# A change to a kernel

A Trainium2 kernel in Tile. Each change is traced through the code before it is run; then its result is given, and at the end why.

## The inputs

From the reference program:

~~~python
D_MODEL = 1024
BATCH = 1
SEQ = 512
DEPTH = 2
N_MIXERS = 2
HEAD_DIM = 128
N_MAIN_HEADS = 12
N_MEM_HEADS = 4
N_MEM = 256
INNER = (N_MAIN_HEADS + N_MEM_HEADS) * HEAD_DIM
MAIN_W = N_MAIN_HEADS * HEAD_DIM
MEM_W = N_MEM_HEADS * HEAD_DIM
RET_KEY_DIM = HEAD_DIM // 2
BLOCK_Q = 128
RET_CHUNK = 128
ROPE_BASE = 10000.0
EPS = 1e-6
NEG = -1e30
FOX_IN = 3 * MAIN_W + N_MAIN_HEADS + MEM_W + INNER
RET_IN = 2 * N_MAIN_HEADS * RET_KEY_DIM + MAIN_W + MEM_W + INNER
N_FOX = len(range(0, DEPTH, N_MIXERS))
N_RET = len(range(1, DEPTH, N_MIXERS))
DEPTH_2 = 1
CHUNK = 64
CONV_A_GROUPS = 8
CONV_A_GROUP_DIM = D_MODEL // 16
CONV_A_DIM = CONV_A_GROUPS * CONV_A_GROUP_DIM
CONV_A_WIDTH = 3
DN_HEADS = 4
DN_HEAD_DIM = D_MODEL // 8
DN_DIM = DN_HEADS * DN_HEAD_DIM
DN_CONV_WIDTH = 4
MIX_DIM = CONV_A_DIM + DN_DIM
IN_PROJ_DIM = 3 * CONV_A_DIM + 4 * DN_DIM + 2 * DN_HEADS
N_GROUPS = 4
EXPERTS_PER_GROUP = 8
N_EXPERTS = N_GROUPS * EXPERTS_PER_GROUP
TOP_K = 2
def setup_inputs(seed=0):
    out = dict(first_inputs(seed))
    for name, value in second_inputs(seed + 1).items():
        if name != "x":
            out[name + "_2"] = value
    return out
def setup_inputs(seed=0):
    import zlib
    import numpy as np
    out = dict(_drawn_inputs(seed))
    spreads = {}
    factors = {'mem_norm_g': 6.966}
    for name, (base, spread) in spreads.items():
        noise = np.random.default_rng([zlib.crc32(name.encode()), seed]).standard_normal(out[name].shape)
        drawn = base * np.exp(spread * noise) if base else spread * noise
        out[name] = __import__('jax').numpy.asarray(drawn.astype(out[name].dtype))
    for name, factor in factors.items():
        out[name] = (out[name] * factor).astype(out[name].dtype)
    return out
~~~

## The kernel

This version passes the check below. Parts that the changes do not touch are left out, as marked.

~~~python
import math
from contextlib import ExitStack
import numpy as np
import concourse.bass as bass
import concourse.tile as tile
from concourse import mybir
from concourse.bass import ds
F32 = mybir.dt.float32
F32R = mybir.dt.float32r
I32 = mybir.dt.int32
U32 = mybir.dt.uint32
BF16 = mybir.dt.bfloat16
# ... lines 13 to 15 left out
AX = mybir.AxisListType
PSUM = bass.MemoryType.PSUM
DRAM = bass.MemoryType.DRAM
P = 128
S = 512
NT = S // P
D = 1024
KD = D // P
NMEM = 256
NH = 12
NMH = 4
MAIN = NH * P
INNER = (NH + NMH) * P
EPS = 1e-6
NE = 32
FF = 512
CAP = 56
RT = 64
OCT = 8 * CAP
NPAIR = NE // 2
SLOTS = NE * CAP
MAXOV = 18
DN_ORDER = "f0 f1 z0 a0 s0 f2 a1 s1 f3 z1 a2 s2 a3 s3 z2 z3"
NWA = 12
NWB = 4
SCRATCH = 512
BIG = 2.0 ** 26
# ... lines 43 to 49 stand in the diff
SB = 32
CA = ["ident", "negpos"]
CM = ["iota", "ustrict", "eend", "pcol", "ucol"]
CR = ["cosf", "sinf", "dt", "xi", "zeta", "gc", "hm"]
CD = ["uincl", "lneg", "uneg", "ym"]
DNC = (("k", 2048), ("q", 1536), ("v", 2560))
LB = 16
LANES = S // LB
PLANE = P * P + P
def constants():
    i = np.arange(P)
    c = {}
    c["ident"] = np.eye(P)
    c["negpos"] = np.where(i[None, :] <= i[:, None], 0.0, 1e30)
    c["iota"] = np.broadcast_to(i[None, :], (P, P))
    half = 32
    inv = (1.0 / (np.float32(10000.0) ** (np.arange(half, dtype=np.float32) / np.float32(half)))).astype(np.float32)
    ang = (np.arange(S, dtype=np.float32)[:, None] * inv[None, :]).astype(np.float32).astype(np.float64)
    cos = np.cos(ang).astype(np.float32).reshape(NT, P, half).transpose(1, 0, 2)
    sin = np.sin(ang).astype(np.float32).reshape(NT, P, half).transpose(1, 0, 2)
# ... lines 70 to 79 left out
    c["zeta"] = zeta.T * 0.125
# ... lines 81 to 85 left out
    c["eend"] = np.broadcast_to(np.tile(CAP * (np.arange(NE) + 1.0), NT)[None, :], (P, NT * NE))
    e = np.arange(NE)[None, :]
# ... lines 88 to 92 left out
    c["uincl"] = (i[:, None] <= i[None, :]).astype(float)
    c["ustrict"] = (i[:, None] < i[None, :]).astype(float)
    c["lneg"] = np.where(i[None, :] < i[:, None], 0.0, 1e30)
    c["uneg"] = np.where(i[:, None] <= i[None, :], 0.0, -1e30)
    def lev(b):
        r, q = i[:, None], i[None, :]
        return ((r // (2 * b) == q // (2 * b)) & (r % (2 * b) >= b) & (q % (2 * b) < b)).astype(float)
    c["ym"] = lev(LB).T[:, i % (2 * LB) >= LB]
# ... lines 101 to 114 left out
class Model:
# ... lines 116 to 122 left out
    def pool(self, name, bufs=1, space=None, stack=None, side=None):
# ... lines 124 to 129 left out
    def mm(self, o, l, r, start, stop):
        self.pe.matmul(o, l, r, start=start, stop=stop)
    def tr(self, o, i):
        n = i.shape[0]
        b = i.base_partition() if callable(getattr(i, "base_partition", None)) else 0
        self.pe.transpose(o, i, self.ident[b:b + n, b:b + n])
# ... lines 136 to 139 left out
        V = eng or self.nc.vector
# ... lines 141 to 144 left out
        V.tensor_scalar(out=w, in0=v, scalar1=scale * BIG, scalar2=eps * BIG, op0=ALU.mult, op1=ALU.add)
# ... lines 146 to 150 left out
        yield V.tensor_scalar(out=r.bitcast(I32), in0=w.bitcast(I32), scalar1=-0.5, scalar2=1597463007.0,
                              op0=ALU.mult, op1=ALU.add)
# ... lines 153 to 205 left out
    def split_a(self, pool, src, tag, shape, scale=1.0, h=None, l=None):
# ... lines 207 to 211 left out
        if isinstance(scale, float) and scale == 1.0:
            self.last = nc.vector.tensor_tensor(l, src, h.bitcast(F32), op=ALU.subtract)
# ... lines 214 to 229 left out
    def att(self):
        return self.patt.tile([P, 512], F32, tag="att", name="att")
    def trp(self):
        return self.ptr.tile([P, 512], F32, tag="att", name="trp")
    def proj_T(self, w, hs, n=S, m=P, ps=None, cut=None):
# ... lines 235 to 238 left out
        sl = slice(0, n) if cut is None else slice(cut * n // 2, (cut + 1) * n // 2)
        for k in range(kd):
            self.mm(ps[:m, sl], H[:, k, :], hH[:, k, sl], k == 0, False)
            self.mm(ps[:m, sl], H[:, k, :], hL[:, k, sl], False, False)
            self.mm(ps[:m, sl], L[:, k, :], hH[:, k, sl], False, k == kd - 1)
        return ps
    def proj_few(self, pool, src, c0, m, hs, cuts=1, between=None):
        nc = self.nc
        hH, hL = hs
        raw = pool.tile([P, KD, c0 + m], F32, tag="fewr", name="fewr")
        w = pool.tile([P, KD, 64], F32R, tag="few", name="few")
# ... lines 250 to 254 left out
        for c in range(cuts):
            sl = slice(c * S // cuts, (c + 1) * S // cuts)
            for k in range(KD):
                if k:
                    self.mm(ps[:32, sl], w[:, k, 0:32], hL[:, k, sl], False, False)
                self.mm(ps[:64, sl], w[:, k, :], hH[:, k, sl], k == 0, k == KD - 1)
                if not k:
                    self.mm(ps[:32, sl], w[:, k, 0:32], hL[:, k, sl], False, False)
# ... lines 263 to 265 left out
    def proj_tok(self, ps, w, hs, t):
        hH, hL = hs
        m = KD // len(w)
        for k in range(KD):
# ... lines 270 to 273 left out
            self.mm(ps, b, H[:, k % m, :], False, k == KD - 1)
    def load_vecs(self, names):
        nc, A = self.nc, self.A
        src = {"fg": A["ffn_norm_g_2"][0].rearrange("(k p) -> k p", p=P),
# ... lines 278 to 285 left out
               "mx": A["mix_norm_g_2"][0].rearrange("(k p) -> k p", p=P)}
# ... lines 287 to 295 left out
        ps = self.trp()
        self.tr(ps[:, :n], v)
        nc.vector.tensor_copy(vt, ps[:, :n])
    def square(self, x, o):
        j = self.junkp.tile([P, D], BF16, tag=self.junkt, name="junk")
        self.nc.scalar.activation(j[:, :x.shape[1]], x, AF.Square, accum_out=o)
    def gain(self, pool, row, tag="gb"):
        gb = pool.tile([P, D], F32, tag=tag, name=tag)
        self.nc.sync.dma_start(gb, row.to_broadcast([P, D]))
# ... lines 305 to 309 left out
    def to_feat(self, x, t, hs, g=None):
        for q in range(2):
            ps = self.att() if t % 2 else self.trp()
# ... lines 313 to 321 left out
    def norm_rows(self, x, xg, t, g, hs):
# ... lines 323 to 325 left out
        r = self.rsqrt(self.sm, ss, "rs", 1.0 / D, EPS)
        self.scaled(xg, x, r)
        self.to_feat(xg, t, hs, g)
    def last_tiles(self):
        return [self.hp.tile([P, D], F32, tag=f"xl{n}", name="xl") for n in range(2)]
    def norm_steps(self, pool, g, hs):
        nc = self.nc
        xg = [pool.tile([P, D], F32, tag=f"xs{t}", name="xs") for t in range(2)] + self.last_tiles()
        ss = [pool.tile([P, 2], F32, tag=f"ss{t}", name="ss") for t in range(NT)]
        def step(t, nh):
            self.square(self.x[:, t, nh * 512:(nh + 1) * 512], ss[t][:, nh:nh + 1])
            if nh:
                a = self.sm.tile([P, 1], F32, tag="ss", name="ssa")
                nc.vector.tensor_tensor(a, ss[t][:, 0:1], ss[t][:, 1:2], op=ALU.add)
                self.scaled(xg[t], self.x[:, t, :], self.rsqrt(self.sm, a, "rs", 1.0 / D, EPS))
        return step, lambda t: self.to_feat(xg[t], t, hs, g)
    def norm2_steps(self, pool, gf, g2, hs):
        nc = self.nc
        V, G = nc.vector, nc.gpsimd
        xg = [pool.tile([P, D], F32, tag=f"xs{t}", name="xs") for t in range(2)] + self.last_tiles()
        ss = [pool.tile([P, 2, 2], F32, tag=f"ss{t}", name="ss") for t in range(NT)]
        s1 = self.sm.tile([P, NT], F32, tag="s1", bufs=1, name="s1")
        def step(t, nh):
            sl = slice(nh * 512, (nh + 1) * 512)
            x = self.x[:, t, sl]
            G.tensor_tensor(xg[t][:, sl], x, gf[:, sl], op=ALU.mult)
            self.square(x, ss[t][:, 0, nh:nh + 1])
            self.square(xg[t][:, sl], ss[t][:, 1, nh:nh + 1])
            if nh:
# ... lines 355 to 360 left out
                self.scaled(x, x, self.rsqrt(self.sm, w, "rs", 1.0 / D, EPS * EPS))
        def feat(t):
            self.to_feat(self.x[:, t, :], t, hs, g2)
            if t % 2:
                r = self.rsqrt(self.sm, s1[:, t - 1:t + 1], f"rx{t}", 1.0 / D, EPS)
# ... lines 366 to 368 left out
    def run(self):
# ... lines 370 to 378 left out
        self.ident = self.cst.tile([P, P], F32, tag="ident", name="ident")
        self.x = self.cst.tile([P, NT, D], F32, tag="x", name="x")
# ... lines 381 to 383 left out
        self.hs = (self.hp.tile([P, KD, S], F32R, tag="hH", name="hH"),
                   self.hp.tile([P, KD, S], F32R, tag="hL", name="hL"))
# ... lines 386 to 391 left out
        m1 = ExitStack()
        xp = self.pool("xs0", 1, stack=m1)
        self.mp = self.pool("mp", 1, stack=m1)
        mem = self.mp.tile([P, 2, D], F32, tag="mem", name="mem")
# ... lines 396 to 399 left out
        nc.sync.dma_start(self.ident, A["ca"][:, 0:P])
# ... lines 401 to 403 left out
        memT = (self.mp.tile([P, KD, NMEM], F32R, tag="mH", name="mH"),
                self.mp.tile([P, KD, NMEM], F32R, tag="mL", name="mL"))
        r = []
        for t in range(2):
# ... lines 408 to 414 left out
            r.append(self.rsqrt(self.mp, a, f"mr{t}", 1.0 / D, EPS))
# ... lines 416 to 423 left out
        self.load_vecs(["fg", "cw", "aw", "ag", "dg", "ng1", "fn", "mx"])
        nc.vector.tensor_tensor(self.vec["fn"], self.vec["fn"], self.vec["mx"], op=ALU.mult)
        nc.sync.dma_start(self.hm64, A["cr"][:, self.off["hm"][0]:self.off["hm"][0] + 2])
        gen = self.mem_kv(1, memT, kv1, r, rb)
        for t in range(NT):
            next(gen)
            xg = xp.tile([P, D], F32, tag="xg", bufs=XB, name="xg")
# ... lines 431 to 434 left out
        m1.close()
# ... lines 436 to 465 left out
        V, SC = nc.vector, nc.scalar
# ... lines 467 to 508 left out
    def fox(self):
        nc, A = self.nc, self.A
        V, SC, G = nc.vector, nc.scalar, nc.gpsimd
# ... lines 512 to 524 left out
        V.tensor_scalar(out=ab, in0=xf, scalar1=-1.0, scalar2=None, op0=ALU.mult)
        V.tensor_tensor(ab, ab, xf, op=ALU.max)
        SC.activation(ab, ab, AF.Exp, scale=-1.0)
        SC.activation(ab, ab, AF.Ln, bias=1.0)
        V.scalar_tensor_tensor(out=xf, in0=xf, scalar=0.0, in1=ab, op0=ALU.min, op1=ALU.subtract)
        V.tensor_tensor_scan(ab, self.ones_row(cp), xf, initial=0.0, op0=ALU.mult, op1=ALU.add)
# ... lines 531 to 534 left out
        wk = self.pool("foxw", 2, stack=st)
# ... lines 536 to 538 left out
        for pr in range(8):
# ... lines 540 to 549 left out
            if pr < 6:
                for j in range(2):
                    ps = self.proj_T(self.piece(Wr[:, :, MAIN + c0 + j * P:MAIN + c0 + (j + 1) * P]), self.hs)
                    k0 = wk.tile([P, P], F32, tag=f"k{j}f", bufs=1, name="k0")
# ... lines 554 to 593 left out
        V, SC, G = nc.vector, nc.scalar, nc.gpsimd
# ... lines 595 to 636 left out
    def pair(pool, h, l, bufs=1):
# ... lines 638 to 645 left out
        V, SC = nc.vector, nc.scalar
# ... lines 647 to 676 left out
    def out_proj(self, W, h0, heads, steps=None):
# ... lines 678 to 680 left out
        def mms(ps, t, kq, w, f, e):
            H, L = w
            for k in range(2):
                a, b = heads[kq * 2 + k]
                a, b = a[:, t * P:(t + 1) * P], b[:, t * P:(t + 1) * P]
                self.mm(ps, a, H[:, k, :], f and k == 0, False)
                self.mm(ps, a, L[:, k, :], False, False)
                self.mm(ps, b, H[:, k, :], False, e and k == 1)
# ... lines 689 to 696 left out
        for nh in range(2):
            ts = range(2 if steps else NT)
# ... lines 699 to 717 left out
    def out_router(self, W, heads):
        nc, A, rp = self.nc, self.A, self.rp
        V, SC = nc.vector, nc.scalar
# ... lines 721 to 726 left out
        self.lgg = rp.tile([P, NT, 8], F32, tag="lgg", name="lgg")
        nc.gpsimd.memset(self.lgg, -3e38)
        self.lge = rp.tile([P, NT, NE], F32, tag="lge", name="lge")
# ... lines 730 to 732 left out
        iota = self.const(cm, "iota")
# ... lines 734 to 737 left out
        V.tensor_scalar(out=self.ioh[:, P:], in0=iota[:, :OCT // 2 - P], scalar1=float(P), scalar2=None, op0=ALU.add)
        rt = rp.tile([P, 2 * P], F32, tag="rt", name="rt")
        self.eend = rt[:, 0:P]
        self.onesb, self.ustb = (rt[:, (2 + n) * 64:(3 + n) * 64].bitcast(BF16) for n in range(2))
        self.e64b = rp.tile([1, P], BF16, tag="e64b", name="e64b")
# ... lines 743 to 746 left out
        V.tensor_scalar(out=self.e64b, in0=self.eend[0:1, :], scalar1=float(-CAP), scalar2=None, op0=ALU.add)
# ... lines 748 to 785 left out
        def mms(ps, t, kq, w, f, e):
            H, L = w
            for k in range(2):
                a, b = heads[kq * 2 + k]
                a, b = a[:, t * P:(t + 1) * P], b[:, t * P:(t + 1) * P]
                self.mm(ps, a, H[:, k, :], f and k == 0, False)
                self.mm(ps, a, L[:, k, :], False, False)
                self.mm(ps, b, H[:, k, :], False, e and k == 1)
# ... lines 794 to 822 left out
        V, SC, G = nc.vector, nc.scalar, nc.gpsimd
        st = ExitStack()
        wk = self.pool("retw", 1, stack=st)
# ... lines 826 to 898 left out
    def ret_pair(self, wk, pr, rot, v, dT, xi, zeta, gc):
        nc = self.nc
        V, SC, G = nc.vector, nc.scalar, nc.gpsimd
# ... lines 902 to 946 left out
        for j in range(2):
# ... lines 948 to 952 left out
            V.tensor_tensor(on[:, :, j, :], po[j].rearrange("p (g n) -> p g n", g=4),
                            r[:, :, None].to_broadcast([P, 4, P]), op=ALU.mult)
        return on
    def dn(self):
        nc, A = self.nc, self.A
        V, SC, G = nc.vector, nc.scalar, nc.gpsimd
        st = ExitStack()
        cp = self.pool("dnc", 1, stack=st, side="right")
        wk = self.pool("dnw", 1, stack=st, side="right")
# ... lines 962 to 966 left out
        db = cp.tile([P, 4], F32, tag="dtb", name="dtb")
        nc.sync.dma_start(al, A["dn_a_log_2"].to_broadcast([P, 4]))
        nc.sync.dma_start(db, A["dn_dt_bias_2"].to_broadcast([P, 4]))
        pre = {}
        def first():
# ... lines 972 to 976 left out
        ps = self.proj_few(cp, Wr[:, :, 3488:3592], 96, 8, self.hs, cuts=2, between=first)
# ... lines 978 to 982 left out
        pt = self.trp()
# ... lines 984 to 986 left out
        def small(n):
            return cp.tile([P, NT, 4], F32, tag=n, name=n)
        beta, x, u, gg, Gc, eG, nbG, hb = (small(n) for n in ("beta", "sx", "su", "gg", "Gc", "eG", "nbG", "hb"))
        SC.activation(beta, bv[:, :, 0:4], AF.Tanh, scale=0.5)
        V.tensor_scalar(out=beta, in0=beta, scalar1=0.5, scalar2=0.5, op0=ALU.mult, op1=ALU.add)
        V.tensor_scalar(out=hb, in0=beta, scalar1=0.5, scalar2=None, op0=ALU.mult)
        V.tensor_tensor(x, bv[:, :, 4:8], db[:, None, :].to_broadcast([P, NT, 4]), op=ALU.add)
        V.tensor_scalar(out=u, in0=x, scalar1=-1.0, scalar2=None, op0=ALU.mult)
        V.tensor_tensor(u, u, x, op=ALU.max)
        SC.activation(u, u, AF.Exp, scale=-1.0)
        SC.activation(u, u, AF.Ln, bias=1.0)
        V.scalar_tensor_tensor(out=u.rearrange("p t h -> p (t h)"), in0=x.rearrange("p t h -> p (t h)"), scalar=0.0,
                               in1=u.rearrange("p t h -> p (t h)"), op0=ALU.max, op1=ALU.add)
        SC.activation(al, al, AF.Exp)
        V.tensor_scalar(out=al, in0=al, scalar1=-1.0, scalar2=None, op0=ALU.mult)
        V.tensor_tensor(gg, u, al[:, None, :].to_broadcast([P, NT, 4]), op=ALU.mult)
        pg = self.trp()
        self.mm(pg[:, :16], C["uincl"], gg.rearrange("p t h -> p (t h)"), True, True)
        V.tensor_copy(Gc.rearrange("p t h -> p (t h)"), pg[:, :16])
        pg = self.trp()
        self.tr(pg[:16, :P], Gc.rearrange("p t h -> p (t h)"))
        gt = cp.tile([16, P], F32, tag="gt", name="gt")
        V.tensor_copy(gt, pg[:16, :P])
# ... lines 1010 to 1012 left out
        V.scalar_tensor_tensor(out=nbG.rearrange("p t h -> p (t h)"), in0=beta.rearrange("p t h -> p (t h)"),
                               scalar=-1.0, in1=eG.rearrange("p t h -> p (t h)"), op0=ALU.mult, op1=ALU.mult)
        sc = dict(beta=beta, hb=hb, Gc=Gc, eG=eG, nbG=nbG)
# ... lines 1016 to 1022 left out
        gens = [self.dn_head(wk, h, Wr, C, sc, None if h else pre) for h in range(4)]
# ... lines 1024 to 1048 left out
    def lane_inverse(self, wk, A, XX):
        nc, Q = self.nc, self.nc.sync
        V = nc.vector
# ... lines 1052 to 1056 left out
        X = x[:, 0]
        V.tensor_scalar(out=X, in0=a, scalar1=-1.0, scalar2=None, op0=ALU.mult)
        V.memset(X.rearrange("p i n -> p (i n)")[:, 0:LB * LB:LB + 1], 1.0)
        for j in range(1, LB - 1):
            n = LB - 1 - j
            t = tm[:, :n * j].rearrange("p (i n) -> p i n", n=j)
            V.tensor_tensor(t, a[:, j + 1:, j:j + 1].to_broadcast([LANES, n, j]),
                            X[:, j:j + 1, 0:j].to_broadcast([LANES, n, j]), op=ALU.mult)
            V.tensor_tensor(X[:, j + 1:, 0:j], X[:, j + 1:, 0:j], t, op=ALU.subtract)
        Q.dma_start(self.lanes(self.ldx), X)
        V.tensor_copy(x[:, 1], X.rearrange("p i n -> p n i"))
# ... lines 1068 to 1077 left out
    def short_conv(self, wk, ct, Wr, C):
        nc = self.nc
        V, SC, G = nc.vector, nc.scalar, nc.gpsimd
        pss = []
        for i in (2, 0, 1):
            pss.append(self.proj_T(self.piece(Wr[:, :, i * 512 + ct * P:i * 512 + (ct + 1) * P]), self.hs))
        c = wk.tile([P, S], F32, tag="cs", bufs=2, name="cs")
        SC.activation(c, pss[0], AF.Copy)
        aw = self.vec["aw"]
        V.tensor_tensor(c, pss[1], c, op=ALU.mult)
        y = self.conv(wk, c, 3, lambda j: aw[:, j * 4 + ct:j * 4 + ct + 1])
        V.tensor_tensor(y, y, pss[2], op=ALU.mult)
        sq = wk.tile([P, S], F32, tag="cs", bufs=2, name="csq")
        SC.activation(sq, y, AF.Square)
        ps = self.trp()
# ... lines 1093 to 1095 left out
        V.tensor_reduce(ss, ps.rearrange("p (g n) -> p g n", n=64), axis=AX.X, op=ALU.add)
        r = self.rsqrt(self.sm, ss, "sc", 1.0 / 64, EPS)
        pb = self.trp()
        for t in range(NT):
            rb = wk.tile([P, 2, 64], F32, tag="rb", bufs=2, name="rb")
            V.tensor_copy(rb, r[:, t * 2:t * 2 + 2, None].to_broadcast([P, 2, 64]))
            self.tr(pb[:, t * P:(t + 1) * P], rb.rearrange("p g n -> p (g n)"))
        o = wk.tile([P, S], F32, tag="cs", bufs=2, name="ot")
        V.scalar_tensor_tensor(out=o, in0=pb, scalar=self.vec["ag"][:, ct:ct + 1], in1=y, op0=ALU.mult, op1=ALU.mult)
        return self.split_a(self.op, o, "o", [P, S])
    def dn_head(self, wk, h, Wr, C, sc, pre):
        nc = self.nc
        V, SC, G = nc.vector, nc.scalar, nc.gpsimd
        cw = self.vec["cw"]
        B4 = [P, NT, P]
        def T4(tag, bufs=1):
# ... lines 1112 to 1114 left out
        def bc(a):
            return a.to_broadcast(B4)
        def per_tok(a):
            return a[:, :, None].to_broadcast(B4)
        def bmat(m):
            return m[:, None, :].to_broadcast(B4)
# ... lines 1121 to 1123 left out
        for n, (nm, c0) in enumerate(DNC):
# ... lines 1125 to 1134 left out
            pt = self.att() if nm != "v" else self.trp()
            for t in range(NT):
                self.tr(pt[:, t * P:(t + 1) * P], s[:, t * P:(t + 1) * P])
            if nm == "v":
                V.tensor_tensor(vb, v4(pt), per_tok(sc["hb"][:, :, h]), op=ALU.mult)
# ... lines 1140 to 1143 left out
            u = float(P) if nm == "q" else 1.0
            r = self.rsqrt(self.sm, ss[:, n * NT:(n + 1) * NT], "dr", u, 4 * EPS * u)
            V.tensor_tensor(Kh if nm == "k" else Qh, v4(pt), per_tok(r), op=ALU.mult)
        Gh = sc["Gc"][:, :, h]
        gb = T4("gb")
        nc.sync.dma_start(gb, self.gd[:, h:h + 1, :].rearrange("t h n -> h t n").to_broadcast(B4))
        tmp = T4("dtmp", 2)
        V.tensor_tensor(tmp, gb, per_tok(Gh), op=ALU.subtract)
# ... lines 1152 to 1161 left out
        def trans(dst, src):
            p = self.trp()
# ... lines 1164 to 1167 left out
        pA = self.att()
# ... lines 1169 to 1171 left out
        for t in range(NT):
            V.scalar_tensor_tensor(out=A[:, t, :], in0=v4(pA)[:, t, :], scalar=sc["beta"][:, t, h:h + 1],
                                   in1=E[:, t, :], op0=ALU.mult, op1=ALU.mult)
        XX = wk.tile([P, 2 * NT, P], F32, tag="XX", bufs=2, name="XX")
        self.lane_inverse(wk, A, XX)
        X, XT = XX[:, :NT, :], XX[:, NT:, :]
        trans(QT, Qh)
        pI = self.att()
        for t in range(NT):
            self.mm(pI[:, t * P:(t + 1) * P], KT[:, t, :], QT[:, t, :], True, True)
        V.tensor_tensor(ET, v4(pI), ET, op=ALU.mult)
# ... lines 1183 to 1185 left out
        for s in range(4, 7):
# ... lines 1187 to 1193 left out
            if b >= SB:
                Y, pY, px, pt = T4("Y", 2), self.att(), None, self.att()
# ... lines 1196 to 1203 left out
                for t in range(NT):
                    for i, j, e in bl:
                        self.mm(pt[i:j, t * b:(t + 1) * b], X[i:j, t, i:j], Y[i:j, t, :b], True, True)
                if s < 6:
                    px = self.att()
                    i, j, e = bl[0]
                    for t in range(NT):
                        self.mm(px[j:e, t * b:(t + 1) * b], Y[i:j, t, :b], X[i:j, t, i:j], True, True)
                    V.tensor_tensor(X[j:e, :, i:j], X[j:e, :, i:j], pv(px, j, e), op=ALU.subtract)
# ... lines 1213 to 1217 left out
            pY = self.att()
# ... lines 1219 to 1221 left out
            V.tensor_tensor(cols(Y, 1), pY[:, :256].rearrange("p (t q r) -> p t q r", t=NT, r=b),
                            m[:, None].to_broadcast([P, NT, 64 // b, b]), op=ALU.mult)
            pt = self.att()
            for t in range(NT):
                self.mm(pt[:, t * 64:(t + 1) * 64], X[:, t, :], cols(Y, 1)[:, t], True, True)
            px = self.att()
            for i in (0, 32, 64):
                for t in range(NT):
                    self.mm(px[i:i + 2 * b, t * b:(t + 1) * b], Y[i:i + 2 * b, t, i:i + 2 * b],
                            X[i:i + 2 * b, t, i:i + b], True, True)
                V.tensor_tensor(X[i:i + 2 * b, :, i:i + b], X[i:i + 2 * b, :, i:i + b],
# ... lines 1233 to 1237 left out
        for t in range(NT):
            r = vb[:, t, :]
            if t:
                pk = self.trp()
                self.mm(pk[:, :P], KT[:, t, :], St, True, True)
                V.scalar_tensor_tensor(out=r, in0=pk[:, :P], scalar=sc["nbG"][:, t, h:h + 1], in1=r,
                                       op0=ALU.mult, op1=ALU.add)
            pv = self.trp()
# ... lines 1246 to 1248 left out
            po = self.att()
# ... lines 1250 to 1252 left out
            if t < NT - 1:
                pS = self.trp()
# ... lines 1255 to 1263 left out
            if t:
                V.scalar_tensor_tensor(out=on[:, t, :], in0=po[:, P:2 * P], scalar=sc["eG"][:, t, h:h + 1],
# ... lines 1266 to 1272 left out
        po = self.att()
# ... lines 1274 to 1276 left out
    def moe(self, psd):
        nc, A = self.nc, self.A
        V, SC, G = nc.vector, nc.scalar, nc.gpsimd
# ... lines 1280 to 1283 left out
        wk = self.pool("mwk", 1, stack=st)
        self.wk = wk
        self.junkp, self.junkt = wk, "mhT"
        blks = []
        octs = [dict(base=float(q * OCT), n=OCT) for q in range(NPAIR // 4)]
        for p in range(NPAIR):
# ... lines 1290 to 1293 left out
            cols = [min((p % 4 * 2 + j) * CAP, OCT - RT) for j in range(2)]
            blks.append(dict(pair=p, oct=octs[p // 4], cols=cols, w=w, n=2, cut=p == NPAIR - 1))
        nb = NPAIR
        self.oct0 = octs[0]
        self.route(mc)
        for q in octs:
            q["dest"] = self.dest
        psd.close()
        self.pg = self.pool("pg", 2, PSUM)
        self.pd = self.pool("pd", 1, PSUM)
# ... lines 1304 to 1306 left out
        blks[0]["first"] = True
        ov = []
        for p in range(nb):
            more = p + 1 < nb
            def sums():
                if p:
                    self.combine(blks[p - 1], [(t, n) for n in range(2) for t in range(NT)])
                self.slots(blks[p], self.last)
                if more and p % 4 == 3:
                    self.build_S(octs[p // 4 + 1], self.last)
# ... lines 1317 to 1326 left out
            if more:
# ... lines 1328 to 1331 left out
                self.gates(blks[p + 1], self.last)
# ... lines 1333 to 1335 left out
                if not p:
                    ov.extend(self.spill(mc, self.last))
# ... lines 1338 to 1340 left out
            else:
                self.down(blks[p], 0, lambda: self.act_T(blks[p], 1, "S3"))
        wd = blks[-1]["w"]["d", 1].rearrange("(p k) n -> p k n", k=4)
        wx = [self.wtile().rearrange("p (k n) -> p k n", k=2) for _ in range(2)]
        for n in range(2):
            for k in range(2):
                c = slice(n * 512, (n + 1) * 512)
                nc.sync.dma_start(wx[k][:, :, c], wd[:, 2 * k:2 * k + 2, c])
        gb = self.wtile()[:, 0:D]
        nc.sync.dma_start(gb, A["final_norm_g_2"][None, :].to_broadcast([P, D]))
        ot = [self.wtile().rearrange("p (t d) -> p t d", t=2) for _ in range(2)]
        self.final2(TAIL, gb, ot, blks[-1], wx)
        self.overflow(mc, wk, gb, ot, *ov)
    def route(self, mc):
        nc = self.nc
        V, SC = nc.vector, nc.scalar
        wk = self.wk
        cnt = [0, 0]
        def T(n, tag=None):
            cnt[0] += 1
            if n == NE:
                cnt[1] += 1
                i = cnt[1] + 1
                return sc[i // 4 + 1][:, i % 4 * P:(i % 4 + 1) * P].rearrange("p (t n) -> p t n", t=NT)
            return wk.tile([P, NT, n], F32, tag=tag or f"r{cnt[0]}", name=f"r{cnt[0]}")
        def b(a, n):
# ... lines 1367 to 1416 stand in the diff
        r = gx[:, :, 3:4]
        rr = self.rsqrt(self.sm, self.ss4, "rm", 1.0 / D, EPS, G)
        G.tensor_copy(r[:, :, 0], rr)
        dg, dx = T(4), T(NE)
        d2, ng, nm, gs = T(1), T(1), T(1), T(2)
        gp, sm = gs[:, :, 0:1], gs[:, :, 1:2]
        for n, m in ((ng, gm), (nm, m1)):
            G.tensor_tensor(n, m, r, op=ALU.mult)
            G.tensor_scalar(out=n, in0=n, scalar1=-1.0, scalar2=None, op0=ALU.mult)
        G.tensor_tensor(d2, m2, m1, op=ALU.subtract)
        G.tensor_tensor(d2, d2, r, op=ALU.mult)
        SC.activation(d2, d2, AF.Exp)
        for e, v, n, o in ((dg, self.lgg[:, :, 0:4], ng, gp), (dx, lm, nm, sm)):
            for t in range(NT):
                SC.activation(e[:, t, :], v[:, t, :], AF.Exp, scale=r[:, t, :], bias=n[:, t, :], accum_out=o[:, t, :])
        rec = V.reciprocal(gs, gs)
        self.after(rec, first)
        s = T(1)
        G.tensor_tensor(d2, d2, sm, op=ALU.mult)
        G.tensor_tensor(s, sm, d2, op=ALU.add)
# ... lines 1437 to 1440 left out
        G.tensor_copy(gx[:, :, 1:2], mi[:, :, 0:1])
# ... lines 1442 to 1448 left out
    def spill(self, mc, last):
        nc = self.nc
        V = nc.vector
        oh, ohf, sl, ge, q, sc, onesb = self.rt
        pt = self.att()
        for t in range(NT):
            self.mm(pt[:, :NE], onesb, ohf[:, t * NE:(t + 1) * NE], t == 0, t == NT - 1)
        cnt = sc[:, 0 * NE:1 * NE]
        V.tensor_copy(cnt, pt[:, :NE])
        nb = sc[:, 1 * NE:2 * NE]
        V.tensor_scalar(out=nb, in0=cnt, scalar1=float(CAP), scalar2=None, op0=ALU.is_gt)
        for m in range(2, S // CAP + 1):
            V.scalar_tensor_tensor(out=nb, in0=cnt, scalar=float(CAP * m), in1=nb, op0=ALU.is_gt, op1=ALU.add)
        end = sc[:, 2 * NE:3 * NE]
        ones = sc[:, 3 * NE:4 * NE]
        self.after(V.memset(ones, 1.0), last)
        V.tensor_tensor_scan(end, ones, nb, initial=0.0, op0=ALU.mult, op1=ALU.add)
        base = sc[:, 4 * NE:5 * NE]
        V.tensor_tensor(base, end, nb, op=ALU.subtract)
        ebt = mc.tile([P, MAXOV], F32, tag="ebt", name="ebt")
        for i in range(MAXOV):
            cmp = sc[:, (5 + i % 2) * NE:(6 + i % 2) * NE]
            V.tensor_scalar(out=cmp, in0=end, scalar1=float(i), scalar2=None, op0=ALU.is_le)
            V.tensor_reduce(ebt[:, i:i + 1], cmp, axis=AX.X, op=ALU.add)
        V.tensor_scalar(out=ebt, in0=ebt, scalar1=float(NE - 1), scalar2=None, op0=ALU.min)
        tab = mc.tile([1, MAXOV + 1], I32, tag="tab", name="tab")
        V.tensor_copy(tab[:, :MAXOV], ebt[0:1, :])
        V.tensor_copy(tab[:, MAXOV:MAXOV + 1], end[0:1, NE - 1:NE])
        V.tensor_scalar(out=base, in0=base, scalar1=float(CAP), scalar2=float(SLOTS), op0=ALU.mult, op1=ALU.add)
        eend = self.eend[:, :NE]
        V.tensor_tensor(base, base, eend, op=ALU.subtract)
        V.tensor_scalar(out=base, in0=base, scalar1=float(-(1 << 20)), scalar2=None, op0=ALU.add)
        gv = ge.rearrange("p (t n) -> p t n", n=NE)
        V.tensor_tensor(gv, gv, base[:, None, :].to_broadcast([P, NT, NE]), op=ALU.mult)
        V.tensor_tensor(sl, sl, ge, op=ALU.add)
        V.tensor_tensor(q, oh.rearrange("p i t n -> p i (t n)"), sl[:, None, :].to_broadcast([P, 2, P]), op=ALU.mult)
# ... lines 1485 to 1499 stand in the diff
                    self.after(i, last)
                ds.append(db)
# ... lines 1502 to 1514 stand in the diff
        hT = blk["hT"] = wk.tile([P, KD, OCT], F32, tag="mhT", name="mhT")
# ... lines 1516 to 1522 stand in the diff
            if k % 2:
                nc.vector.tensor_scalar(out=hT[:, k, :n], in0=pss[k][:, :n], scalar1=self.gv[:, k:k + 1], scalar2=None,
                                        op0=ALU.mult)
# ... lines 1526 to 1537 stand in the diff
                    mms(k, t)
                put(k)
    def slot_rows(self):
        self.rows = self.wk.tile([P, 2, S], U16, tag="rows", name="rows")
        for i in range(2):
            ps = self.att()
            for t in range(NT):
                c = i * NT + t
                self.mm(ps[:, t * P:(t + 1) * P], self.dest[:, c:c + 1].to_broadcast([P, P]), self.ident, True, True)
            self.nc.vector.tensor_scalar(out=self.rows[:, i, :], in0=ps, scalar1=60000.0, scalar2=None, op0=ALU.min)
        self.grow = self.wk.tile([P, 2, S], F32, tag="grow", name="grow")
        for i in range(2):
            ps = self.att()
            for t in range(NT):
                for h in range(2):
                    self.mm(ps[h * RT:(h + 1) * RT, t * P:(t + 1) * P],
                            self.gr[:, t, i, h:h + 1].to_broadcast([P, RT]), self.ident, True, True)
            self.nc.scalar.activation(self.grow[:, i, :], ps, AF.Copy)
    def slots(self, blk, last):
        wk, V = self.wk, self.nc.vector
        blk["ST"] = [wk.tile([P, S], F32R, tag=f"ST{s}", name=f"ST{s}") for s in range(2)]
        for s, o in enumerate(blk["ST"]):
            c = self.pcol[:, s, blk["pair"]:blk["pair"] + 1]
            i = V.tensor_scalar(out=o, in0=self.rows[:, 0, :], scalar1=c, scalar2=None, op0=ALU.is_equal)
            self.after(i, last)
            self.last = V.scalar_tensor_tensor(out=o, in0=self.rows[:, 1, :], scalar=c, in1=o.bitcast(F32),
                                               op0=ALU.is_equal, op1=ALU.add)
    def slot_T(self, blk):
        wk, SC = self.wk, self.nc.scalar
        ps = self.trp()
        for t in range(NT):
            self.tr(ps[:, t * P:(t + 1) * P], blk["oct"]["S3"][:, t, :P].bitcast(F32))
# ... lines 1570 to 1573 left out
    def gates(self, blk, last=None):
        wk, V = self.wk, self.nc.vector
        a = wk.tile([P, 2, 2], F32, tag="ga", bufs=2, name="ga")
        for j in range(2):
            for i in range(2):
                junk = wk.tile([P, S], BF16, tag="gj", name="gj")
                x = V.scalar_tensor_tensor(out=junk, in0=self.rows[:, i, :], scalar=self.ucol[:, j, blk["pair"]:blk["pair"] + 1],
                                           in1=self.grow[:, i, :], op0=ALU.is_equal, op1=ALU.mult,
                                           accum_out=a[:, i, j:j + 1])
                if last:
                    self.after(x, last)
        us = wk.tile([P, 2], F32, tag="us", bufs=2, name="us")
        self.last = V.tensor_tensor(us, a[:, 0, :], a[:, 1, :], op=ALU.add)
        blk["us"] = us
    def gates_any(self, blk):
        nc, wk = self.nc, self.wk
        V = nc.vector
        ps = self.trp()
        S3 = blk["oct"]["S3"]
        for t in range(NT):
            self.mm(ps[:, :8], S3[:, t, :P], self.gxs[:, t, :], t == 0, t == NT - 1)
# ... lines 1595 to 1597 left out
        V.tensor_tensor(a[:, 4:5], a[:, 1:2], blk["e"], op=ALU.is_equal)
        V.tensor_scalar(out=a[:, 5:6], in0=a[:, 4:5], scalar1=-1.0, scalar2=1.0, op0=ALU.mult, op1=ALU.add)
        V.tensor_tensor(a[:, 5:6], a[:, 5:6], a[:, 2:3], op=ALU.mult)
        V.scalar_tensor_tensor(out=a[:, 6:7], in0=a[:, 0:1], scalar=a[:, 4:5], in1=a[:, 5:6], op0=ALU.mult, op1=ALU.add)
# ... lines 1602 to 1607 left out
    def gate_up(self, blk, j, hold=False, half=None):
        nc, wk = self.nc, self.wk
        w, hT, c = blk["w"], blk["oct"]["hT"], blk["cols"][j]
        pg = self.pg.tile([P, 512], F32, tag="pg", name="pg")
        for hf in range(2):
            wt = []
            for n in ("g", "u"):
                x = self.wtile()
                xv = x.rearrange("p (k f) -> p k f", k=4)
                nc.sync.dma_start(xv, w[n, j].rearrange("(p k) f -> p k f", k=KD)[:, hf * 4:hf * 4 + 4, :])
                wt.append(xv)
            for k in range(4):
                kk = hf * 4 + k
                for i in range(2):
                    self.mm(pg[i * RT:(i + 1) * RT, :], hT[:, kk, c:c + RT], wt[i][:, k, :],
                            kk == 0, kk == KD - 1)
            if half and not hf:
                half()
        blk["pg", j] = pg
        if not hold:
            self.gu_out(blk, j)
    def gu_out(self, blk, j):
        nc, wk, pg = self.nc, self.wk, blk["pg", j]
        gu = wk.tile([P, 4, P], F32, tag="yh1" if "first" in blk and not j else "yl1", name="gu")
        nc.scalar.activation(gu, pg.rearrange("p (n k) -> p k n", k=4), AF.Copy, scale=blk["us"][:, j:j + 1])
# ... lines 1633 to 1637 left out
    def act_T(self, blk, j, tag="rt"):
        nc, wk = self.nc, self.wk
        V, SC = nc.vector, nc.scalar
        guk = blk["gu", j]
        ps = self.trp()
# ... lines 1643 to 1647 left out
        V.scalar_tensor_tensor(out=th, in0=th, scalar=1.0, in1=pv[:, :, 0, :], op0=ALU.add, op1=ALU.mult)
        self.last = V.scalar_tensor_tensor(out=th, in0=th, scalar=0.5, in1=pv[:, :, 1, :], op0=ALU.mult, op1=ALU.mult)
        blk["h2", j] = th
    def down(self, blk, j, half=None):
        nc = self.nc
        if j == 0:
            blk["pd"] = [self.pd.tile([P, 512], F32, tag=f"pd{i}", name=f"pd{i}") for i in range(2)]
# ... lines 1655 to 1661 left out
    def down_k(self, blk, j, k, x, halves):
        h2, pd = blk["h2", j], blk["pd"]
        if blk["cut"]:
            for nh in halves:
                for q in range(2):
                    i = q ^ j
                    self.mm(pd[nh][i * RT:(i + 1) * RT, q * 256:(q + 1) * 256], h2[:, k, :],
                            x[:, nh * 512 + q * 256:nh * 512 + (q + 1) * 256], k == 0, k == 3)
            return
        for i in range(2):
            nh = i ^ j
            self.mm(pd[nh][i * RT:(i + 1) * RT, :], h2[:, k, :], x[:, nh * 512:(nh + 1) * 512], k == 0, k == 3)
    def y_out(self, blk, halves=(0, 1), engs=None):
        nc, wk = self.nc, self.wk
        V, SC = engs or (nc.vector, nc.scalar)
        blk.setdefault("y", [])
        for nh in halves:
# ... lines 1679 to 1681 left out
            pd, ST = blk["pd"][nh][lo:hi, :], [x[lo:hi, :] for x in blk["ST"]]
            h, l = yh[lo:hi, :], yl[lo:hi, :]
            SC.activation(h, pd, AF.Copy)
            V.tensor_tensor(l, pd, h.bitcast(F32), op=ALU.subtract)
            cs = [(slice(0, 256), 0), (slice(256, 512), 1)] if blk["cut"] else [(slice(0, 512), nh)]
            blk["y"].append([(h[:, c], l[:, c], ST[q], c) for c, q in cs])
    def combine(self, blk, parts):
        for t, nh in parts:
            ps = self.att()
            self.combine_mm(blk, t, nh, ps)
            xv = self.x[:, t, nh * 512:(nh + 1) * 512]
            self.last = self.nc.vector.tensor_tensor(xv, ps, xv, op=ALU.add)
    def combine_mm(self, blk, t, nh, ps, start=True):
# ... lines 1695 to 1697 left out
    def overflow(self, mc, wk, gb, ot, dest, ebt, tab):
        nc, A, tc = self.nc, self.A, self.tc
        V = nc.vector
        V.memset(self.ioh[:, CAP:P], 60000)
        ob = mc.tile([P, 2], F32, tag="ob", name="ob")
        V.memset(ob[:, 0:1], float(SLOTS))
# ... lines 1704 to 1707 left out
        with tc.For_i(0, n, 1) as iv:
            e = nc.values_load(tab[0:1, bass.ds(iv, 1)], engines=[mybir.EngineType.SP], min_val=0, max_val=NE - 1,
                               skip_runtime_bounds_check_because="clamped to the last expert on chip")
# ... lines 1711 to 1713 left out
            V.tensor_scalar(out=sel, in0=self.io[:, :MAXOV], scalar1=ob[:, 1:2], scalar2=None,
                            op0=ALU.is_equal)
            V.tensor_tensor(sel, sel, ebt, op=ALU.mult)
            ecol = wk.tile([P, 1], F32, tag="ecol", name="ecol")
            V.tensor_reduce(ecol, sel, axis=AX.X, op=ALU.add)
            one = dict(base=ob[:, 0:1], n=P, dest=dest)
            blk = dict(oct=one, cols=(0,), w=w, n=1, e=ecol, cut=False)
            self.build_S(one)
# ... lines 1722 to 1729 left out
            V.tensor_scalar(out=ob[:, 0:1], in0=ob[:, 0:1], scalar1=float(CAP), scalar2=None, op0=ALU.add)
            V.tensor_scalar(out=ob[:, 1:2], in0=ob[:, 1:2], scalar1=1.0, scalar2=None, op0=ALU.add)
            self.final2(TAIL2, gb, ot)
    def final2(self, seq, gb, ot, blk=None, wx=None):
        nc, sm = self.nc, self.sm
        V, SC, G = self.ordered(nc.vector), self.ordered(nc.scalar), nc.gpsimd
# ... lines 1736 to 1744 left out
        for op in seq.split():
# ... lines 1746 to 1761 left out
            c = slice(0, D) if n is None else slice(n * H, (n + 1) * H)
# ... lines 1763 to 1766 left out
            if op in "xc" and (i, n) not in ps:
                ps[i, n] = self.att() if n or i < 2 else self.pg.tile([P, H], F32, tag="pg", name="pg")
            if op == "x":
                self.mm(ps[i, n], self.ident, x, True, False)
# ... lines 1771 to 1796 left out
def kernel(**inputs):
# ... lines 1798 to 1807 left out
    out = nc.dram_tensor("out_0_dram", (1, S, D), F32, kind="ExternalOutput").ap()
# ... lines 1809 to 1813 left out
~~~

## The check

Each version is built for the chip and then run in the instruction-level simulator with its race detector on. The run must end, and the outputs must be finite and agree with the reference within bounds. A version can fail by a data race, a semaphore race, a deadlock, NaN or inf, wrong values, a read of memory that it has not written, or a refusal by the build. The simulator fills memory that was never written with NaN and refuses most reads of bytes that still belong to an earlier tile. Tile gives a tile its slot at its first write; tiles of one tag take their slots in the order in which the code first writes them, while other ready work may be reordered; a deadlock over slots is found when the kernel is built.

## Change 1, to the kernel above

~~~diff
--- before.py
+++ after.py
@@ -43,7 +43,8 @@
 TAIL = ("p00 p01 y0 x01 p10 c00 a00 g00 c10 a10 g10 p11 y1 q00 q10 c20 a20 c30 x11 c01 q01 c11 q11 c21 a30 q20 g20 "
         "a21 q30 q21 g21 c31 n0 a31 q31 N0 n2 n2 n2 n2 s00 v01 d00 d01 u11 m11 s10 d10 d11 N2 v3 s2 d2 d3 w01 w11")
 TAIL2 = "q00 q01 q10 q11 q20 q21 q30 q31 N0 N2 v0 d0 v1 d1 v2 d2 v3 d3"
-NWARM = 28
+NWARM = 8
+GROUPS = ((0, 2), (2, 4))
 XB = 3
 LASTP = ((0, 0, 0), (1, 1, 2))
 PARTS = {2: (0, 6), 4: (6, 4), 7: (10, 6)}
@@ -1367,50 +1368,62 @@
             return a.to_broadcast([P, NT, n])
         def fl(a):
             return a.rearrange("p t n -> p (t n)")
-        def top(v, n):
-            m, i = (sc[2][:, k * 32:k * 32 + 32].rearrange("p (t n) -> p t n", t=NT) for k in (2 * n, 2 * n + 1))
-            i = i.bitcast(U32)
-            for t in range(NT):
-                V.max(out=m[:, t, :], in_=v[:, t, :])
-                V.max_index(out=i[:, t, :], in_max=m[:, t, :], in_values=v[:, t, :])
-            return m, i
-        onesb, eend = self.onesb, self.eend
+        def small(k):
+            return sc[2][:, k * 32:k * 32 + 32].rearrange("p (t n) -> p t n", t=NT)
+        def top(v, m, i, t):
+            V.max(out=m[:, t, :], in_=v[:, t, :])
+            V.max_index(out=i[:, t, :], in_max=m[:, t, :], in_values=v[:, t, :])
+        onesb = self.onesb
         iota = self.io
         sc = [wk.tile([P, 512], F32, tag=n, name="sc") for n in ("yh0", "yl0", "yh1", "yl1")]
-        gm, gi = top(self.lgg, 0)
-        ne = T(4)
-        V.tensor_tensor(ne, iota[:, None, :4].to_broadcast([P, NT, 4]), b(gi[:, :, 0:1], 4), op=ALU.not_equal)
-        lm = T(NE)
-        V.scalar_tensor_tensor(out=fl(lm).rearrange("p (g e) -> p g e", e=8),
-                               in0=fl(ne)[:, :, None].to_broadcast([P, NT * 4, 8]), scalar=-1e30,
-                               in1=fl(self.lge).rearrange("p (g e) -> p g e", e=8), op0=ALU.mult, op1=ALU.add)
+        gm, gi, mx, mi = (small(k) for k in range(4))
+        gi, mi = gi.bitcast(U32), mi.bitcast(U32)
+        ne, lm = T(4), T(NE)
         oh = sc[0][:, 0:2 * P].rearrange("p (i t n) -> p i t n", i=2, t=NT)
         sl, ge = sc[0][:, 2 * P:3 * P], sc[0][:, 3 * P:]
         q = sc[1][:, 0:2 * P].rearrange("p (i n) -> p i n", i=2)
-        mx, mi = top(lm, 1)
-        for i in range(2):
-            V.tensor_tensor(oh[:, i], iota[:, None, :NE].to_broadcast([P, NT, NE]), b(mi[:, :, i:i + 1], NE),
-                            op=ALU.is_equal)
-        gm, m1, m2 = gm[:, :, 0:1], mx[:, :, 0:1], mx[:, :, 1:2]
         ohb = mc.tile([P, NT, NE], BF16, tag="ohb", name="ohb")
-        V.tensor_tensor(ohb, oh[:, 0], oh[:, 1], op=ALU.add)
         ohf = fl(ohb)
-        pp = self.att()
-        self.mm(pp[:, :P], onesb[0:1, :], self.e64b, True, False)
-        for s in range(NT):
-            self.mm(pp[:, s * NE:P], onesb if s else self.ustb, ohf[:, :P - s * NE], False, s == NT - 1)
-        pw = self.trp()
-        for i in range(NWARM):
-            self.mm(pw[:, :P], self.ident, self.x[:, NT - 1, D - P:], True, True)
-        V.tensor_tensor(ge, pp[:, :P], eend, op=ALU.is_ge)
-        V.scalar_tensor_tensor(out=sl, in0=ge, scalar=float(1 << 20), in1=pp[:, :P], op0=ALU.mult, op1=ALU.add)
-        ohv = oh.rearrange("p i t n -> p i (t n)")
-        V.tensor_tensor(q, ohv, sl[:, None, :].to_broadcast([P, 2, P]), op=ALU.mult)
         dest = mc.tile([P, 2 * NT], F32, tag="dest", name="dest")
-        V.tensor_reduce(dest, q.rearrange("p i (t n) -> p (i t) n", n=NE), axis=AX.X, op=ALU.add)
         self.oct0["dest"] = self.dest = dest
         self.rt = (oh, ohf, sl, ge, q, sc[1][:, 2 * P:], onesb)
-        self.build_S(self.oct0)
+        for a, b_ in GROUPS:
+            g, m = slice(a, b_), b_ - a
+            c = slice(a * NE, b_ * NE)
+            for t in range(a, b_):
+                top(self.lgg, gm, gi, t)
+            V.tensor_tensor(ne[:, g, :], iota[:, None, :4].to_broadcast([P, m, 4]),
+                            gi[:, g, 0:1].to_broadcast([P, m, 4]), op=ALU.not_equal)
+            V.scalar_tensor_tensor(out=fl(lm)[:, c].rearrange("p (g e) -> p g e", e=8),
+                                   in0=fl(ne)[:, a * 4:b_ * 4, None].to_broadcast([P, m * 4, 8]), scalar=-1e30,
+                                   in1=fl(self.lge)[:, c].rearrange("p (g e) -> p g e", e=8), op0=ALU.mult, op1=ALU.add)
+            for t in range(a, b_):
+                top(lm, mx, mi, t)
+            for i in range(2):
+                V.tensor_tensor(oh[:, i, g], iota[:, None, :NE].to_broadcast([P, m, NE]),
+                                mi[:, g, i:i + 1].to_broadcast([P, m, NE]), op=ALU.is_equal)
+            V.tensor_tensor(ohb[:, g], oh[:, 0, g], oh[:, 1, g], op=ALU.add)
+            pp = self.att()
+            n = m * NE
+            self.mm(pp[:, :n], onesb[0:1, :], self.e64b[:, c], True, False)
+            for t in range(a):
+                for u in range(m):
+                    self.mm(pp[:, u * NE:(u + 1) * NE], onesb, ohf[:, t * NE:(t + 1) * NE], False, False)
+            for u in range(m):
+                self.mm(pp[:, u * NE:n], onesb if u else self.ustb, ohf[:, a * NE:b_ * NE - u * NE], False, u == m - 1)
+            if a == 0:
+                pw = self.trp()
+                for i in range(NWARM):
+                    self.mm(pw[:, :P], self.ident, self.x[:, NT - 1, D - P:], True, True)
+            V.tensor_tensor(ge[:, c], pp[:, :n], self.eend[:, c], op=ALU.is_ge)
+            V.scalar_tensor_tensor(out=sl[:, c], in0=ge[:, c], scalar=float(1 << 20), in1=pp[:, :n], op0=ALU.mult,
+                                   op1=ALU.add)
+            V.tensor_tensor(q[:, :, c], oh[:, :, g, :].rearrange("p i t n -> p i (t n)"),
+                            sl[:, None, c].to_broadcast([P, 2, n]), op=ALU.mult)
+            V.tensor_reduce(dest.rearrange("p (i t) -> p i t", i=2)[:, :, g],
+                            q.rearrange("p i (t n) -> p i t n", n=NE)[:, :, g, :], axis=AX.X, op=ALU.add)
+            self.build_S(self.oct0, ts=range(a, b_))
+        gm, m1, m2 = gm[:, :, 0:1], mx[:, :, 0:1], mx[:, :, 1:2]
         first = self.last
         G = nc.gpsimd
         gx = T(4)
@@ -1485,15 +1498,17 @@
         dest = mc.tile([P, 2 * NT], F32, tag="dest2", name="dest2")
         V.tensor_reduce(dest, q.rearrange("p i (t n) -> p (i t) n", n=NE), axis=AX.X, op=ALU.add)
         return dest, ebt, tab
-    def build_S(self, blk, last=None):
+    def build_S(self, blk, last=None, ts=range(NT)):
         nc, wk = self.nc, self.wk
         V = nc.vector
-        S3 = wk.tile([P, NT, OCT], F32R, tag="S3", name="S3")
+        if "S3" not in blk or not ts[0]:
+            blk["S3"] = wk.tile([P, NT, OCT], F32R, tag="S3", name="S3")
+        S3 = blk["S3"]
         dest, n = blk["dest"], min(blk["n"], OCT // 2)
         ds = []
         for h in range(blk["n"] // n):
             if h or not isinstance(blk["base"], float) or blk["base"]:
-                db = wk.tile([P, 2 * NT], F32, tag=f"db{h}", name="db")
+                db = wk.tile([P, 2 * NT], F32, tag=f"db{h}", bufs=2 if h else 1, name="db")
                 i = V.tensor_scalar(out=db, in0=dest, scalar1=blk["base"] + h * n if h else blk["base"], scalar2=None,
                                     op0=ALU.subtract)
                 if last:
@@ -1502,13 +1517,12 @@
             else:
                 ds.append(dest)
         io = self.ioh[:, :n]
-        for t in range(NT):
+        for t in ts:
             for h, d in enumerate(ds):
                 o = S3[:, t, h * n:(h + 1) * n]
                 V.tensor_scalar(out=o, in0=io, scalar1=d[:, t:t + 1], scalar2=None, op0=ALU.is_equal)
                 self.last = V.scalar_tensor_tensor(out=o, in0=io, scalar=d[:, NT + t:NT + t + 1],
                                                    in1=o.bitcast(F32), op0=ALU.is_equal, op1=ALU.add)
-        blk["S3"] = S3
     def gather_T(self, blk, first=False):
         nc, wk = self.nc, self.wk
         n, S3 = blk["n"], blk["S3"]
@@ -1516,7 +1530,8 @@
         pss = {}
         def mms(k, t):
             if k not in pss:
-                pss[k] = self.att()
+                pss[k] = self.pg.tile([P, 512], F32, tag="pg", name="pg") if first and k in (3, 4) else \
+                    self.pd.tile([P, 512], F32, tag=f"pd{k - 5}", name="pd") if first and k in (5, 6) else self.att()
             for c, part in enumerate(self.xs):
                 self.mm(pss[k][:, :n], part[:, t, k, :], S3[:, t, :n], t == 0 and c == 0, t == NT - 1 and c == 1)
         def put(k):
@@ -1526,12 +1541,13 @@
             else:
                 nc.scalar.activation(hT[:, k, :n], pss[k][:, :n], AF.Copy, scale=self.gv[:, k:k + 1])
         if first:
-            for k0 in (0, 4):
-                for t in range(NT):
-                    for k in range(k0, k0 + 4):
-                        mms(k, t)
-                        if t == NT - 1:
-                            put(k)
+            for k in range(KD - 1):
+                for t in range(2):
+                    mms(k, t)
+            for k in range(KD):
+                for t in range(2 if k < KD - 1 else 0, NT):
+                    mms(k, t)
+                put(k)
         else:
             for k in range(KD):
                 for t in range(NT):
~~~

### Trace

1. The hunks, in order.
- Constants: `NWARM` 28 to 8; new `GROUPS = ((0, 2), (2, 4))`.
- `route`: the routing chain runs once per group on two token tiles. It touches `sc[0..2]`, `ne`, `lm`, `ohb`, `dest`, one `pp = self.att()` per group, and `pw` in group 0 only. `build_S` is called once per group.
- `build_S`: new argument `ts`; `S3` is allocated when `ts[0]` is 0 or `blk` has no `S3` yet; tag `db1` gets `bufs=2`.
- `gather_T`: with `first`, k = 3, 4 use tag `pg`, k = 5, 6 use `pd0`, `pd1`, and k = 0, 1, 2, 7 use `att`; the loop order is new.

2. Views in `sc[2]`. `small(k)` gives columns 0:32, 32:64, 64:96 and 96:128 for `gm, gi, mx, mi`, the columns that the old `top(.., 0)` and `top(.., 1)` used. `T(NE)` for `lm` has i = 2, so it is `sc[1][:, 256:384]`. `q` is `sc[1][:, 0:256]`, so the two are disjoint. The order of calls `T(4)`, `T(NE)` is unchanged, and the tags `r1` and onward keep their meaning.

3. Slices of the VectorE chain. Group 0: g = 0:2, c = 0:64, n = 64. Group 1: g = 2:4, c = 64:128.
- `fl(lm)[:, c]` rearranged with e = 8 is [P, 8, 8]; `fl(ne)[:, 8:16, None]` broadcast to [P, 8, 8] matches it.
- `oh[:, :, g, :]` merges (t n): t has step 32 and n has count 32, so the merge is contiguous and gives [P, 2, 64].
- The reduce reads [P, 2, 2, 32], three free dims, and writes `dest` viewed as [P, 2, 2] with steps 4 and 1. Group 0 writes columns 0, 1, 4, 5 and group 1 writes 2, 3, 6, 7.
- `rearrange("p (g e) -> p g e")` uses a string, so the local slice `g` does not interfere. The lambda-like `b` is still defined, and the loop uses `b_`.

4. The position count in `pp`. Does each token still get e64 plus the count of earlier picks?
- Group 0: the seed writes 0:64 with `start=True`. u = 0 adds `ustb` on tiles 0, 1 into 0:64. u = 1 adds `onesb` on `ohf[:, 0:32]` into 32:64, so tile 1 gets the total of tile 0.
- Group 1: the seed is `e64b[:, 64:128]`. t = 0, 1 with u = 0, 1 add both earlier totals into both blocks. u = 0 adds `ustb` on `ohf[:, 64:128]`. u = 1 adds `ohf[:, 64:96]`, tile 2, into 32:64, which is tile 3.
- The seed covers all 128 partitions and all n columns, so every later matmul finds its written-bits set and accumulates. The sums equal the old ones, and `self.eend[:, c]` is the matching slice.

5. The read of `dest` in the first `build_S`. For `oct0`, `base` is 0.0, `blk["n"]` is OCT = 448, and n = min(448, 224) = 224, so h runs over 0 and 1.
- h = 0: the condition is false (`h` is 0, `base` is a float and is 0.0), so `ds.append(dest)`. Its reads are `d[:, t:t+1]` and `d[:, NT+t:NT+t+1]` for t = 0, 1, that is columns 0, 1, 4, 5. These are written.
- h = 1: the condition is true, and the code issues `V.tensor_scalar(out=db, in0=dest, scalar1=224.0, op0=ALU.subtract)`. `in0` is the whole `dest`, eight columns; `ts` does not narrow it.
- Who has written columns 2, 3, 6, 7 at that point? `dest = mc.tile([P, 2 * NT], F32, tag="dest")` is created just before the loop, with no memset. Its only writer is the `tensor_reduce`, and group 0's covers columns 0, 1, 4, 5.
- Could ordering rescue it? Group 1's reduce is traced after this read. Tile tracks that pair as write-after-read and keeps the read first.
- So on every schedule this instruction reads 16 bytes per partition that `dest` has not written. The old code reduced all eight columns before `build_S`.
- If those bytes held an earlier tile, the read is refused as another tile's data. `mc` is used late in the kernel, after the attention and delta-rule pools have closed, so reuse of the bytes is likely; the line that opens `mc` is left out. If they were never written, they hold NaN, which would land in `db` columns 2, 3, 6, 7 if the read were let through. Those columns are not read for t = 0, 1, so in that case the fault is the unwritten read alone and no NaN reaches an output.

6. The rest of `build_S`. The second call has `ts[0]` = 2 and `"S3"` in `blk`, so it reuses the tile and fills t = 2, 3; by then `dest` is whole. `db1` with two slots holds both calls' tiles; the growth is 32 bytes per partition, so no space sum is needed. Every `db1` allocation passes `bufs=2`. In `overflow`, n = 128 gives h = 0 only, with `bufs=1`. Default calls have `ts[0]` = 0 and allocate afresh.

7. PSUM slots in `route`. Two `att` tiles and one `trp` tile are taken. Each `pp` is released after its `sl` instruction, which waits on nothing from a later tile, so no cycle forms. `pw` is written only, 8 times.

8. `gather_T` with `first`. The first loop opens k = 0..6 with t = 0, 1: three `att` tiles, two `pg` tiles and `pd0`, `pd1`, seven live banks, each its own tile.
- The second loop finishes k = 0 with t = 2, 3 and calls `put(0)`. k = 7 runs t = 0..3 on a fourth `att` tile.
- Flags: `start` at t = 0, c = 0, and `stop` at t = 3, c = 1, once per k. A `start` clears only its own bank, so the open groups do not disturb one another.
- Is there a slot cycle on `att`? The old loop held four `att` tiles at once, k0..k0+3 over all t, so the pool has at least four slots. Group 1's `pp` is traced before `pss[0]`; with four slots, three `pss` tiles fit together.
- `pg` has `bufs=2` and holds two tiles; `pd0` and `pd1` hold one each, with the shape [P, 512] that `down` uses. They are released at `put`, before `gate_up` and `down` need them.
- The first call of `gather_T` is left out. It must come after `self.pg` and `self.pd` are opened; `blks[0]["first"] = True` follows those lines. n = 448 fits one bank of 512.

9. After the loop, `gm, m1, m2` are sliced from fully written views, and `first = self.last` is the final `build_S` instruction. `spill` reads `oh`, `sl` and `ge` whole, after both groups have written them.

10. Weighing. The arithmetic, the flags and the PSUM slots close. The one fault is in step 5: the h = 1 `tensor_scalar` reads the whole `dest` after group 0 has written half of it, on every schedule. The forecast is a refused read of bytes that this tile has not written. A pass remains possible only if those bytes were never used before and the stray NaN in unused `db` columns goes unflagged.

Verdict before the run: it reads memory that it has not written, or goes out of bounds (chance of passing: 14 in 100).

### Result

The version read memory that it had not written, or went out of bounds.

~~~text
RuntimeError: Attempt to read data for sbuf tensor dest_11924 (id: 1729) accessed memory that's partially uninitialized
~~~

## Trying a fix

Step 5 of the trace found this fault. The message's `dest_11924` is the `dest` of `route`: group 0's `tensor_reduce` writes columns 0, 1, 4, 5, and the h = 1 `tensor_scalar` in `build_S` reads all eight. The repair limits that subtraction to the columns of `ts`.

~~~diff
--- before.py
+++ after.py
@@ -1510,5 +1510,6 @@
             if h or not isinstance(blk["base"], float) or blk["base"]:
                 db = wk.tile([P, 2 * NT], F32, tag=f"db{h}", bufs=2 if h else 1, name="db")
-                i = V.tensor_scalar(out=db, in0=dest, scalar1=blk["base"] + h * n if h else blk["base"], scalar2=None,
+                dv, sv = (a.rearrange("p (i t) -> p i t", t=NT)[:, :, ts[0]:ts[-1] + 1] for a in (db, dest))
+                i = V.tensor_scalar(out=dv, in0=sv, scalar1=blk["base"] + h * n if h else blk["base"], scalar2=None,
                                     op0=ALU.subtract)
                 if last:
~~~

Both views are [P, 2, 2] for a group, so group 0 reads and writes only columns 0, 1, 4, 5 and group 1 only 2, 3, 6, 7; those are exactly the columns the compares take. Default calls still cover all eight. No tile or slot is added. What remains is a second fault hidden so far, most likely in the new `gather_T` order, whose caller is left out. A pass is expected. Chance of passing: 84 in 100.

The patched version passed the check.

The pass confirms that limiting the subtraction to the columns of `ts` cures the unwritten read, in the simulator; the patched version was not run on a chip. The grouped routing, the two slots of `db1` and the new `gather_T` order all stay, and the patch adds no wait. It gives up nothing of the change. The pass does not prove any one of those hunks alone. The printed code shows no other place to mend.

## Why change 1 failed

The rule comes from the check and the message: a VectorE read that covers unwritten bytes of a tile is refused, whether or not the results are used. Before the change, one reduce over all eight columns stood ahead of `build_S` and protected the same line.

By the code only the checker objects: the stray values land in columns of `db` that the loop over `ts` does not read, and the second call takes a new `db`. By the printed code the patch therefore removes the unwritten read and changes no value that is used. A chip was not run.

The trace in hindsight. Step 5 decided it, with the right instruction and columns. Its branch "If those bytes held an earlier tile, the read is refused as another tile's data" is conditional and not borne out: the message reports partially uninitialized memory of `dest` itself, and the guess about reuse rested on the left-out line that opens `mc`. Step 10's "A pass remains possible only if ... unflagged" left a door that the check's rule on unwritten reads closes. Step 8 rested on the left-out call of `gather_T`; the patched version keeps those lines and passes, which settles it for the simulator. The runs showed no second fault.

To carry over. When a producer is split into groups and a consumer is called after each group, check every operand in the consumer that names the whole tile, including helper copies outside the narrowed loop, against the columns written so far.
